# A change to a kernel

A Trainium2 kernel in Tile for eight cores. Each change is traced through the code before it is run; then its result is given, and at the end why.

## The inputs

From the reference program:

~~~python
D_MODEL = 1024
BATCH = 1
SEQ = 1024
DEPTH = 1
CHUNK = 64
QBLOCK = 128
MIX_WIDTH = D_MODEL
DIFF_HEADS = 4
DIFF_DH = 64
DIFF_VD = 2 * DIFF_DH
FOX_HEADS = 8
FOX_DH = 64
ROPE_THETA = 500000.0
ROPE_DIM = DIFF_DH // 4
D_FF = ((8 * D_MODEL // 3 + 255) // 256) * 256
EPS = 1e-5
NEG = -1e30
DIFF_QK_W = DIFF_HEADS * 2 * DIFF_DH
DIFF_V_W = DIFF_HEADS * DIFF_VD
FOX_W = FOX_HEADS * FOX_DH
PROJ_W = 2 * DIFF_QK_W + DIFF_V_W + 3 * FOX_W + FOX_HEADS
SPLITS = (DIFF_QK_W,
          2 * DIFF_QK_W,
          2 * DIFF_QK_W + DIFF_V_W,
          2 * DIFF_QK_W + DIFF_V_W + FOX_W,
          2 * DIFF_QK_W + DIFF_V_W + 2 * FOX_W,
          2 * DIFF_QK_W + DIFF_V_W + 3 * FOX_W)
MIX_WIDTH_2 = D_MODEL
CONV_A_WIDTH = D_MODEL // 4
CONV_A_K = 3
CONV_B_WIDTH = D_MODEL // 4
CONV_B_K = 31
SB_HEAD_DIM = 64
SB_HEADS = (MIX_WIDTH_2 - CONV_A_WIDTH - CONV_B_WIDTH) // SB_HEAD_DIM
SB_WIDTH = SB_HEADS * SB_HEAD_DIM
SB_BLOCK = 128
D_FF_2 = 4 * D_MODEL
def setup_float32(seed=0):
    out = dict(first_inputs(seed))
    for name, value in second_inputs(seed + 1).items():
        if name != "x":
            out[name + "_2"] = value
    return out
def setup_float32(seed=0):
    import zlib
    import numpy as np
    out = dict(_drawn_inputs(seed))
    spreads = {}
    factors = {'lam_q2': 2.773,
     'subln_g': 3.939,
     'norm2_g': 3.525,
     'g_attn_2': 3.025,
     'b_conv_b_2': 22.937,
     'ln_b_g_2': 64.0,
     'ln_b_b_2': 64.0,
     'g_ffn_2': 11.287,
     'g_final_2': 8.032}
    for name, (base, spread) in spreads.items():
        noise = np.random.default_rng([zlib.crc32(name.encode()), seed]).standard_normal(out[name].shape)
        drawn = base * np.exp(spread * noise) if base else spread * noise
        out[name] = __import__('jax').numpy.asarray(drawn.astype(out[name].dtype))
    for name, factor in factors.items():
        out[name] = (out[name] * factor).astype(out[name].dtype)
    return out
def setup_inputs():
    return {k: jnp.asarray(v).astype(jnp.bfloat16) for k, v in setup_float32(0).items()}
~~~

## The kernel

This version passes the check below. Parts that the changes do not touch are left out, as marked.

~~~python
import contextlib
import struct
import ml_dtypes
import numpy as np
import concourse.bass as bass
from concourse import mybir
AX = ("core_a", "core_b", "hbm")
A = mybir.AluOpType
F = mybir.ActivationFunctionType
BF = mybir.dt.bfloat16
F32 = mybir.dt.float32
# ... lines 12 to 18 stand in the diff
        "w_gate": (None, None, AX),
        "w_up": (None, None, AX),
        "w_down": (None, AX, None),
        "w_ff1_2": (None, None, AX),
        "w_ff2_2": (None, AX, None),
    }
def _const_bf():
    i = np.arange(128)
    ident = np.eye(128)
    mask_d = np.where((i[None, :] // 64) <= (i[:, None] // 64), 0.0, NEG)
    mask_f = np.where(i[None, :] <= i[:, None], 0.0, NEG)
    mask_s = np.where(i[:, None] < i[None, :], 0.0, NEG)
    mask_dt = mask_d.T
    mask_ft = mask_f.T
    neg_u = np.where(i[:, None] >= i[None, :], -1.0, 0.0)
    neg_1 = -np.ones((128, 128))
    ones_d = np.full((128, 128), 1.0 / 1024)
# ... lines 36 to 44 left out
    return np.concatenate(
        [ident, mask_d, mask_f, mask_s, neg_u, neg_1, ones_d, rm, mask_dt, mask_ft, dm, hot.reshape(128, 64)], axis=1
# ... lines 47 to 50 left out
def _const_f32():
# ... lines 52 to 66 left out
    return np.concatenate([tri, ones], axis=1), np.concatenate([c, s], axis=1).astype(np.float16)
def kernel(tc, ins, outs):
    with contextlib.ExitStack() as st:
        st.enter_context(tc.manual_schedule())
        _kernel(tc, ins, outs, st)
# ... lines 72 to 78 stand in the diff
    later_d = nc.inline_tensor(_const_later(), name="later_const")
    rope_d = nc.inline_tensor(np.ascontiguousarray(rope_np), name="rope_const")
    pool = st.enter_context(tc.sbuf_pool(name="sb", bufs=1))
    wk = st.enter_context(tc.sbuf_pool(name="wk", bufs=2))
    s1c = contextlib.ExitStack()
    s1 = s1c.enter_context(tc.sbuf_pool(name="s1", bufs=1))
    pp = st.enter_context(tc.psum_pool(name="pp", bufs=8))
    def ps(shape=(128, 512), dt=F32):
        return pp.tile(list(shape), dt, name="ps", tag="ps")
# ... lines 88 to 91 left out
    rD = pool.tile([128, 8, 128], HF, name="rD")
    rF = pool.tile([128, 8, 64], HF, name="rF")
    rC = pool.tile([128, 8, 64], HF, name="rC")
    rO = pool.tile([128, 8, 64], HF, name="rO")
    rs = [pool.tile([128, 8, 512], BF, name="rs%d" % h) for h in range(2)]
    xs = s1.tile([128, 1024], BF, name="xs")
# ... lines 98 to 103 stand in the diff
    dm = cb[:, 1280:1312]
    hot = cb[:, 1312:1376].rearrange("p (a b) -> p a b", a=8)
    eps1 = pool.tile([128, 4], F32, name="eps1")
    nc.vector.memset(eps1[:, 0:1], 1e-5)
    nc.vector.memset(eps1[:, 1:2], 1e-6)
    nc.vector.memset(eps1[:, 2:3], -0.5)
    e5, e6, mhalf = eps1[:, 0:1], eps1[:, 1:2], eps1[:, 2:3]
    warm = pool.tile([128, 1], F32, name="warm")
    nc.scalar.activation(warm[:], e5, F.Sqrt)
    prm = pool.tile([56, 128], BF, name="prm")
# ... lines 114 to 117 left out
    rope = s1.tile([128, 2, 2, 512], HF, name="rope")
# ... lines 119 to 123 left out
    wi = ins["w_in"][0].rearrange("(c p) n -> p c n", p=128)
    wqk = pool.tile([128, 8, 256], BF, name="wqk", tag="wqk")
    wv = pool.tile([128, 8, 193], BF, name="wv", tag="wv")
    for j, base in enumerate((0, 512, 1536, 2048)):
        nc.sync.dma_start(out=wqk[:, :, j * 64 : (j + 1) * 64], in_=wi[:, :, bass.ds(pid * 64 + base, 64)])
    for b0 in (0, 64):
# ... lines 130 to 135 stand in the diff
            shared_outs=[hT1[:], h2T[:], rD[:], rF[:], rs[0][:], rs[1][:], rC[:], rO[:]],
            sems=24,
        )
    )
# ... lines 140 to 142 left out
    QdT = s1.tile([128, 8, 2, 64], HF, name="QdT")
    KdT = s1.tile([128, 8, 2, 64], HF, name="KdT")
    QfT = s1.tile([128, 8, 2, 64], HF, name="QfT")
    KfT = s1.tile([128, 8, 2, 64], HF, name="KfT")
    V = s1.tile([128, 8, 194], HF, name="V")
    wcr = s1.tile([35, 32], BF, name="wcr")
    nc.gpsimd.memset(wcr[:], 0.0)
    for t in (QdT, KdT, QfT, KfT):
        nc.gpsimd.memset(*fill(t[64:128].rearrange("p r a t -> p (r a t)"), 0))
# ... lines 152 to 162 stand in the diff
        if n:
            w = ps()
            for _ in range(n):
                nc.tensor.matmul(w[:], lhsT=ident, rhs=cb[:, 0:512], start=True, stop=True)
    identh = pool.tile([128, 128], HF, name="identh")
    gcol1 = pool.tile([128, 8], F32, name="gcol1")
    g1 = gcol1[:]
    sq0 = s1.tile([128, 1024], BF, name="sq0")
    ss0 = pool.tile([128, 1], F32, name="ss0")
    nc.scalar.activation(sq0[:], xs[:], F.Square, accum_out=ss0[:])
    r0 = pool.tile([128, 1], F32, name="r0")
    nc.scalar.activation(r0[:], ss0[:], F.Sqrt, bias=e5, scale=1.0 / 1024)
    nc.vector.tensor_copy(identh[:], ident)
    identh = identh[:]
    nc.vector.reciprocal(r0[:], r0[:])
    hx = s1.tile([128, 1024], HF, name="hx")
    nc.vector.tensor_scalar(out=hx[:], in0=xs[:], scalar1=r0[:], scalar2=None, op0=A.mult)
    pg1 = ps((128, 512), BF)
    nc.tensor.transpose(pg1[:, 0:8], prm[0:8, :], ident[0:8, 0:8])
    nc.vector.tensor_copy(gcol1[:], pg1[:, 0:8])
    pt = ps((128, 8, 128), HF)
    for c in range(8):
        nc.tensor.transpose(pt[:, c, :], hx[:, c * 128 : (c + 1) * 128], identh)
    for h in range(2):
# ... lines 187 to 201 stand in the diff
        load_g(k)
    nc.sync.dma_start(out=rows[:, 0:128], in_=ins["subln_g"][:, :])
    nc.sync.dma_start(out=rows[:, 128:384], in_=ins["b_conv_b_2"][:, :])
    nc.sync.dma_start(out=rows[:, 384:640], in_=ins["ln_b_g_2"][:, :])
    nc.sync.dma_start(out=rows[:, 640:896], in_=ins["ln_b_b_2"][:, :])
    nc.sync.dma_start(out=wcr[0:31, :], in_=ins["w_conv_b_2"][0, :, bass.ds(pid * 32, 32)])
    nc.sync.dma_start(out=wcr[32:35, :], in_=ins["w_conv_a_2"][0, :, bass.ds(pid * 32, 32)])
    xT = pool.tile([128, 8, 128], F32, name="xT", tag="xT")
    pt2 = ps((128, 8, 128), BF)
    for c in range(8):
        nc.tensor.transpose(pt2[:, c, :], xs[:, c * 128 : (c + 1) * 128], ident)
    nc.scalar.copy(xT[:], pt2[:])
    warmup(WARM1)
    def project(h):
        pq = ps()
        for c in range(8):
            nc.tensor.matmul(pq[:], lhsT=wqk[:, c, 0:128], rhs=hT1[:, :, c, h * 64 : h * 64 + 64], start=c == 0, stop=c == 7)
        ra = s1.tile([128, 512], HF, name="ra", tag="ra", bufs=2)
        rb = s1.tile([128, 512], HF, name="rb", tag="rb", bufs=2)
        nc.vector.tensor_tensor(out=ra[:], in0=pq[:], in1=rope[:, 0, h, :], op=A.mult)
        nc.vector.tensor_tensor(out=rb[:], in0=pq[:], in1=rope[:, 1, h, :], op=A.mult)
        pf = ps()
        for c in range(8):
            nc.tensor.matmul(pf[:], lhsT=wqk[:, c, 128:256], rhs=hT1[:, :, c, h * 64 : h * 64 + 64], start=c == 0, stop=c == 7)
        nc.scalar.activation(QfT[0:64, :, h, :], pf[0:64].rearrange("p (r t) -> p r t", r=8), F.Copy, scale=0.125)
        nc.scalar.copy(KfT[0:64, :, h, :], pf[64:128].rearrange("p (r t) -> p r t", r=8))
        pr = ps()
        nc.tensor.matmul(pr[:], lhsT=identh, rhs=ra[:], start=True, stop=False)
        nc.tensor.matmul(pr[:], lhsT=rm, rhs=rb[:], start=False, stop=True)
        nc.scalar.copy(QdT[0:64, :, h, :], pr[0:64].rearrange("p (r t) -> p r t", r=8))
        nc.vector.tensor_copy(KdT[0:64, :, h, :], pr[64:128].rearrange("p (r t) -> p r t", r=8))
    fgc = s1.tile([128, 8], F32, name="fgc")
    def vproj(j):
        pv = ps((128, 2, 256))
        for i in range(2):
            for c in range(8):
                nc.tensor.matmul(
                    pv[:, i, 0:193], lhsT=hT1[:, 2 * j + i, c, :], rhs=wv[:, c, :], start=c == 0, stop=c == 7
                )
        nc.vector.tensor_copy(fgc[:, 2 * j : 2 * j + 2], pv[:, :, 192])
        nc.scalar.copy(V[:, 2 * j : 2 * j + 2, 0:128], pv[:, :, 0:128])
        nc.vector.tensor_copy(V[:, 2 * j : 2 * j + 2, 129:193], pv[:, :, 128:192])
    class Att:
        def __init__(self, n, QT, KT, rows, mask, maskt, vlo, vn, osend):
            self.rows, self.mask, self.maskt, self.vlo, self.vn, self.osend = rows, mask, maskt, vlo, vn, osend
            self.Q, self.K = (t[:].rearrange("p r a t -> p (r a t)") for t in (QT, KT))
            self.mx = s1.tile([128, 8, 2], F32, name="mx" + n)
            self.nm = s1.tile([128, 8, 4], BF, name="nm" + n)
            self.PT = [s1.tile([128, 4 * g + 4, 512], HF, name="PT%d%s" % (g, n), tag="PT%d" % g) for g in range(2)]
        def scores(self, qt):
            n = (qt + 1) * 128
            for k, (lo, hi) in enumerate([(0, min(n, 512))] + ([(512, n)] if n > 512 else [])):
                s = ps()
                last = hi == n
                nc.tensor.matmul(
                    s[:, 0 : hi - lo], lhsT=self.Q[:, qt * 128 : n], rhs=self.K[:, lo:hi], start=True, stop=not last
                )
                if last:
                    nc.tensor.matmul(s[:, hi - lo - 128 : hi - lo], lhsT=ident, rhs=self.mask, start=False, stop=True)
# ... lines 261 to 269 stand in the diff
                nc.tensor.matmul(
                    pm[0:w, k * 128 : k * 128 + 128], lhsT=self.nm[:, 4 * g + k, 4 - w : 4], rhs=ident, start=True, stop=True
                )
            nc.scalar.copy(self.Q[64 : 64 + w, g * 512 : g * 512 + 512], pm[0:w, :])
        def probs(self, g, kts):
            for kt in kts:
                t0, t1 = max(kt * 128, g * 512), g * 512 + 512
                diag = kt >= 4 * g
                p = ps()
                nc.tensor.matmul(
                    p[:, 0 : t1 - t0], lhsT=self.K[:, kt * 128 : kt * 128 + 128], rhs=self.Q[:, t0:t1], start=True, stop=not diag
                )
                if diag:
                    nc.tensor.matmul(p[:, 0:128], lhsT=ident, rhs=self.maskt, start=False, stop=True)
                nc.scalar.activation(self.PT[g][:, kt, t0 - g * 512 : 512], p[:, 0 : t1 - t0], F.Exp)
        def values(self, qt, on_act):
            o = ps()
            vn = self.vn
            for kt in range(qt + 1):
                nc.tensor.matmul(
                    o[:, 0 : vn + 1], lhsT=self.PT[qt // 4][:, kt, (qt % 4) * 128 : (qt % 4) * 128 + 128],
                    rhs=V[:, kt, self.vlo : self.vlo + vn + 1], start=kt == 0, stop=kt == qt,
                )
            rd = s1.tile([128, 1], F32, name="rd", tag="rd", bufs=4)
            nc.vector.reciprocal(rd[:], o[:, vn : vn + 1])
            if on_act:
                nc.scalar.activation(self.osend[:, qt, :], o[:, 0:vn], F.Copy, scale=rd[:])
            else:
                nc.vector.tensor_scalar(out=self.osend[:, qt, :], in0=o[:, 0:vn], scalar1=rd[:], scalar2=None, op0=A.mult)
            return rd
# ... lines 300 to 313 stand in the diff
    wd = pool.tile([128, 3, 1024], BF, name="wd")
    for t in (wo, wg, wu, wd):
        nc.vector.memset(t[0:1, 0, 0:1], 0.0)
    nc.sync.dma_start(out=wo[:], in_=ins["w_out"][0].rearrange("(c p) n -> p c n", p=128))
    nc.sync.dma_start(out=wg[:, :, 0:352], in_=ins["w_gate"][0].rearrange("(c p) n -> p c n", p=128))
    nc.sync.dma_start(out=wu[:], in_=ins["w_up"][0].rearrange("(c p) n -> p c n", p=128))
    nc.sync.dma_start(out=wd[:, 0:2, :], in_=ins["w_down"][0, 0:256].rearrange("(c p) n -> p c n", p=128))
    nc.sync.dma_start(out=wd[0:96, 2, :], in_=ins["w_down"][0, 256:352])
    lams = pool.tile([1, 4], F32, name="lams")
# ... lines 323 to 381 stand in the diff
        out=lams[:, 0:2], in_=lamt[:].rearrange("o (a b) -> o a b", a=2), op=A.add, axis=mybir.AxisListType.X
    )
    nc.scalar.activation(lams[:, 0:2], lams[:, 0:2], F.Exp)
    nc.vector.tensor_tensor(out=lams[:, 2:3], in0=lams[:, 1:2], in1=lams[:, 0:1], op=A.subtract)
    nc.vector.tensor_scalar(out=lams[:, 2:3], in0=lams[:, 2:3], scalar1=-0.2, scalar2=None, op0=A.add)
    af.probs(1, range(2, 6))
    pb = ps()
    nc.tensor.matmul(pb[:, 0:1], lhsT=onesf[0:1, :], rhs=lams[:, 2:3], start=True, stop=True)
    nc.vector.tensor_copy(neglam, pb[:, 0:1])
    bcr = pool.tile([128, 128 + 768], F32, name="bcr")
    for lo, hi in ((0, 512), (512, 896)):
        pb = ps()
        nc.tensor.matmul(pb[:, 0 : hi - lo], lhsT=onesr[:], rhs=rows[:, lo:hi], start=True, stop=True)
        nc.vector.tensor_copy(bcr[:, lo:hi], pb[:, 0 : hi - lo])
    subg = pool.tile([128, 128], F32, name="subg")
    nc.vector.tensor_scalar(out=subg[:], in0=bcr[:, 0:128], scalar1=0.8, scalar2=None, op0=A.mult)
    gcol = pool.tile([128, 48], F32, name="gcol")
    g2, gf, ga2, gff, gfin = (gcol[:, 8 * k : 8 * k + 8] for k in range(1, 6))
    gfa = pool.tile([128, 8], F32, name="gfa")
    gps2 = ps((128, 512), BF)
    nc.tensor.transpose(gps2[:, 0:48], prm[0:48, :], ident[0:48, 0:48])
    nc.vector.tensor_copy(gcol[:], gps2[:, 0:48])
    wcr4 = pool.tile([35, 4, 32], BF, name="wcr4")
    nc.vector.tensor_copy(wcr4[:], wcr[:].unsqueeze(1).to_broadcast([35, 4, 32]))
    pw = ps((128, 1024), BF)
# ... lines 407 to 417 stand in the diff
    w2b = pool.tile([128, 8, 256], BF, name="w2b", tag="wqk")
    w2qk, w2c = w2b[:, :, 0:128], w2b[:, :, 128:256]
    w2v = pool.tile([128, 8, 193], BF, name="w2v", tag="wv")
    nc.sync.dma_start(out=w2qk[:, :, 0:64], in_=wi2[:, :, bass.ds(pid * 64 + 1280, 64)])
    nc.sync.dma_start(out=w2qk[:, :, 64:128], in_=wi2[:, :, bass.ds(pid * 64 + 1792, 64)])
    for j, base in enumerate((256, 512, 768, 1024)):
# ... lines 424 to 445 stand in the diff
        ptm = ps((128, 4, 128), HF)
        for k, ap in enumerate(first):
            nc.tensor.transpose(ptm[:, k, :], ap, identh)
        nc.vector.tensor_copy(mT[:, 0:4], ptm[:])
        pos = [ps((128, 8, 64)) for h in range(2)]
# ... lines 451 to 459 left out
        ptm2 = ps((128, 4, 128), HF)
        for k, ap in enumerate(second):
            nc.tensor.transpose(ptm2[:, k, :], ap, identh)
        nc.vector.tensor_copy(mT[:, 4:6], ptm2[:, 0:2])
        nc.scalar.copy(mT[:, 6:8], ptm2[:, 2:4])
# ... lines 465 to 468 left out
    def squares(v, tag="sqh"):
        sq = wk.tile([128, 8, 64], BF, name="sqh", tag=tag)
        nc.scalar.activation(sq[:], v, F.Square)
        return sq
    def colsum(sq, w=None):
        pn = ps()
        for c in range(8):
            nc.tensor.matmul(pn[:, 0:64], lhsT=ones_d if w is None else w[:, c, :], rhs=sq[:, c, :], start=c == 0, stop=c == 7)
        return pn
    def rstd_of(src, eps=None):
        r = wk.tile([128, 64], F32, name="rstd", tag="rstd", bufs=4)
        if eps is None:
            nc.scalar.activation(r[:], src, F.Sqrt)
        else:
            nc.scalar.activation(r[:], src, F.Sqrt, bias=eps)
        nc.vector.reciprocal(r[:], r[:])
        return r
    def scaled(v, g):
        xg = wk.tile([128, 8, 64], F32, name="xg", tag="xg")
        nc.vector.tensor_tensor(out=xg[:], in0=v, in1=bc(g, 64), op=A.mult)
        return xg
    def times(xg, r, dst):
        nc.vector.tensor_tensor(out=dst, in0=xg[:], in1=r[:].unsqueeze(1).to_broadcast([128, 8, 64]), op=A.mult)
    def halves(x):
        return [x[:, :, h * 64 : h * 64 + 64] for h in range(2)]
    def finish1(pos, x1):
        xs_, rs_ = halves(x1), halves(xT)
        sqs, xgs = [], []
        for h in range(2):
            nc.vector.tensor_tensor(out=xs_[h], in0=pos[h][:], in1=rs_[h], op=A.add)
            sqs.append(squares(xs_[h]))
            if h == 0:
                xgs.append(scaled(xs_[0], g2))
        sums = [colsum(sq) for sq in sqs]
        for h in range(2):
            r = rstd_of(sums[h][:, 0:64], e5)
            hh = wk.tile([128, 8, 64], HF, name="hh", tag="hs")
            times(xgs[h], r, hh[:])
            xchg(
                h2T[:, h].rearrange("p r c t -> p r (c t)"), hh[:].rearrange("p c t -> p (c t)"), 4 + h,
                repeat="R p f -> S p R f",
            )
            if h == 0:
                xgs.append(scaled(xs_[1], g2))
    x1T = out_proj(
        wo, [mix[:, h, :] for h in range(4)],
# ... lines 515 to 517 left out
    warmup(WARM2)
# ... lines 519 to 522 left out
    wB = pool.tile([128, 8, 32], BF, name="wB")
    wA = pool.tile([96, 32], BF, name="wA")
    def later_parameters():
        nc.vector.tensor_tensor(out=gfa[:], in0=gf, in1=ga2, op=A.mult)
        nc.vector.tensor_scalar(out=lngb[:], in0=bcr[:, 384:896], scalar1=0.5, scalar2=None, op0=A.mult)
        nc.vector.tensor_tensor(out=gf2[:], in0=gf, in1=gf, op=A.mult)
        for c in range(8):
            nc.vector.tensor_scalar(out=gw[:, c, :], in0=ones_d, scalar1=gf2[:, c : c + 1], scalar2=None, op0=A.mult)
        for i in range(4):
            b = slice(32 * i, 32 * i + 32)
            nc.vector.tensor_scalar(
                out=wcf[b, 0:8], in0=wct[b, 0:32].rearrange("p (j i) -> p j i", i=4)[:, :, i],
                scalar1=0.5, scalar2=None, op0=A.mult,
# ... lines 536 to 538 left out
        for j in range(8):
            nc.vector.tensor_scalar(out=wB[:, j, :], in0=dm, scalar1=wcf[:, j : j + 1], scalar2=None, op0=A.mult)
        nc.vector.tensor_scalar(out=wA[:], in0=dm[0:96], scalar1=wcf[0:96, 8:9], scalar2=None, op0=A.mult)
    def down(fp, w, act, ks, h, sem, hooks):
        snd = fp.tile([128, 2, 8, 4, 64], BF, name="snd", tag="snd")
        for m in range(8):
            pd = ps()
            for k, kn in enumerate(ks):
                nc.tensor.matmul(
                    pd[:], lhsT=w[0:kn, k, m * 128 : m * 128 + 128], rhs=act[0:kn, k, :], start=k == 0, stop=k == len(ks) - 1
                )
            dst, src = snd[:, m // 4, :, m % 4, :], pd[:].rearrange("p (r t) -> p r t", r=8)
            if m % 2 or h:
                nc.scalar.copy(dst, src)
            else:
                nc.vector.tensor_copy(dst, src)
            if m % 4 == 3:
                q = m // 4
                xchg(
                    rs[h][:, :, 256 * q : 256 * q + 256], snd[:, q].rearrange("p s m t -> p s (m t)"), sem + q,
                    rearrange="R p S f -> S p R f",
                )
            if m in hooks:
                hooks[m]()
    def reduce_pe(h, resT, dst, r2=None):
        for q in range(2):
# ... lines 565 to 570 left out
            if r2 is None:
                nc.vector.tensor_tensor(out=d, in0=pr[:], in1=res, op=A.add)
            else:
                nc.vector.tensor_tensor(out=d, in0=pr[:], in1=r2[:].unsqueeze(1).to_broadcast([128, 4, 64]), op=A.mult)
                nc.vector.tensor_tensor(out=d, in0=d, in1=res, op=A.add)
    class ReduceSteps:
# ... lines 577 to 579 left out
        def steps(self, lo, hi):
            d = self.dst.rearrange("p m t -> p (m t)")
            n = self.split
            for eng, a, b in ((nc.vector, 0, n), (nc.gpsimd, n, 512)):
                if a == b:
                    continue
                for r in range(lo, hi):
                    if r < 7:
                        first = rs[self.h][:, 0, a:b] if r == 0 else d[:, a:b]
                        eng.tensor_tensor(out=d[:, a:b], in0=first, in1=rs[self.h][:, r + 1, a:b], op=A.add)
            if hi == 8:
                if self.r2 is not None:
                    nc.vector.tensor_tensor(
                        out=self.dst, in0=self.dst, in1=self.r2[:].unsqueeze(1).to_broadcast([128, 8, 64]), op=A.mult
                    )
                nc.vector.tensor_tensor(
                    out=self.dst, in0=self.dst, in1=self.resT[:, :, self.h * 64 : self.h * 64 + 64], op=A.add
                )
    x2n = pool.tile([128, 8, 128], F32, name="x2n")
    x2h = [wk.tile([128, 8, 64], F32, name="x2h%d" % h, tag="x2h") for h in range(2)]
    mid = [{}, {}]
    def mid_a(h):
        mid[h]["sq"] = squares(x2h[h][:])
        xga = wk.tile([128, 8, 64], F32, name="xga", tag="xga")
        nc.vector.tensor_tensor(out=xga[:], in0=x2h[h][:], in1=bc(gfa[:], 64), op=A.mult)
        mid[h]["xga"] = xga
    def mid_b(h):
        sq = mid[h]["sq"]
        mid[h]["p1"], mid[h]["p2"] = colsum(sq), colsum(sq, gw)
    def mid_c(h):
        p1, p2 = mid[h]["p1"], mid[h]["p2"]
        u = wk.tile([128, 64], F32, name="u", tag="u")
        nc.vector.tensor_scalar(out=u[:], in0=p1[:, 0:64], scalar1=1e-6, scalar2=1e-11, op0=A.mult, op1=A.add)
        nc.vector.tensor_tensor(out=u[:], in0=u[:], in1=p2[:, 0:64], op=A.add)
        hh = wk.tile([128, 8, 64], HF, name="hh", tag="hs")
        times(mid[h]["xga"], rstd_of(u[:]), hh[:])
        xchg(hT1[:, :, :, h * 64 : h * 64 + 64], hh[:], 10 + h, repeat="R p c t -> S p R c t")
        r1 = wk.tile([128, 64], F32, name="rstd", tag="rstd", bufs=4)
        nc.scalar.activation(r1[:], p1[:, 0:64], F.Sqrt, bias=e5)
        mid[h]["r1"] = r1
    def mid_d(h):
        r1 = mid[h]["r1"]
        nc.vector.reciprocal(r1[:], r1[:])
        times(scaled(x2h[h][:], gf), r1, x2n[:, :, h * 64 : h * 64 + 64])
    fpc = contextlib.ExitStack()
    fp = fpc.enter_context(tc.sbuf_pool(name="fp", bufs=2, reuse_waits="tile"))
    red0 = ReduceSteps(0, x1T, x2h[0][:])
    for h in range(2):
        act = fp.tile([128, 4, 512], BF, name="act", tag="act")
        for m, mm in enumerate((128, 128, 96)):
            pg, pu = ps(), ps()
# ... lines 631 to 638 left out
            sg = fp.tile([128, 512], F32, name="sg", tag="sg")
            nc.scalar.activation(sg[0:mm], pg[0:mm], F.Silu)
            nc.vector.tensor_tensor(out=act[0:mm, m, :], in0=sg[0:mm], in1=pu[0:mm], op=A.mult)
            if h == 0 and m == 0:
                later_parameters()
            if h == 0 and m == 1:
                wo2 = pool.tile([128, 8, 1024], BF, name="wo2", tag="wo")
                wf2 = pool.tile([128, 4, 1024], BF, name="wf2")
                for t in (wo2, wf2):
                    nc.vector.memset(t[0:1, 0, 0:1], 0.0)
                nc.sync.dma_start(out=wo2[:], in_=ins["w_out_2"][0].rearrange("(c p) n -> p c n", p=128))
                nc.sync.dma_start(out=wf2[:], in_=ins["w_ff2_2"][0].rearrange("(c p) n -> p c n", p=128))
            if h == 1 and m:
                red0.steps(4 * m - 4, 4 * m)
            if h == 1 and m == 2:
                wf1 = pool.tile([128, 8, 512], BF, name="wf1", tag="wff1")
                nc.sync.dma_start(out=wf1[:], in_=ins["w_ff1_2"][0].rearrange("(c p) n -> p c n", p=128))
        if h == 0:
            down(fp, wd, act, (128, 128, 96), h, 6, {})
        else:
            down(
                fp, wd, act, (128, 128, 96), h, 8,
# ... lines 661 to 663 left out
    warmup(WARM3)
# ... lines 665 to 678 left out
    nc.gpsimd.memset(us[:, 0:2], 0.0)
    nc.gpsimd.memset(bs[:, 0:30], 0.0)
    nc.gpsimd.memset(us[:, 1024:1026], 0.0)
# ... lines 682 to 689 stand in the diff
            nc.tensor.matmul(pq[:], lhsT=w2qk[:, c, :], rhs=hT1[:, :, c, h * 64 : h * 64 + 64], start=c == 0, stop=c == 7)
        nc.scalar.activation(Q2T[0:64, :, h, :], pq[0:64].rearrange("p (r t) -> p r t", r=8), F.Copy, scale=0.125)
        nc.vector.tensor_copy(K2T[0:64, :, h, :], pq[64:128].rearrange("p (r t) -> p r t", r=8))
        pcx = ps()
# ... lines 694 to 696 left out
        nc.scalar.activation(th[:], pcx[96:128], F.Tanh, scale=0.5)
        ac = s3.tile([32, 512], F32, name="ac", tag="ac")
        nc.scalar.copy(ac[:], pcx[0:32])
        nc.vector.scalar_tensor_tensor(
            out=ga0[:, :, h, :], in0=th[:].rearrange("p (r t) -> p r t", r=8), scalar=1.0,
            in1=pcx[64:96].rearrange("p (r t) -> p r t", r=8), op0=A.add, op1=A.mult,
        )
        nc.vector.tensor_tensor(
            out=u0[:, :, h, :], in0=pcx[32:64].rearrange("p (r t) -> p r t", r=8),
# ... lines 706 to 713 stand in the diff
    def vproj2(j):
        pv = ps((128, 4, 128))
        for i in range(4):
# ... lines 717 to 726 left out
    def zmat(p, g, sb, stop):
# ... lines 728 to 732 left out
        if diag:
            nc.tensor.matmul(p[:, 0:128], lhsT=ident, rhs=mask_s, start=False, stop=stop)
        return t0, t1
    def softplus(g, sbs):
        for sb in sbs:
            p = ps()
            t0, t1 = zmat(p, g, sb, True)
            nc.scalar.activation(Lt[g][:, sb, t0 - g * 512 : 512], p[:, 0 : t1 - t0], F.Softplus)
    def suffixes(g):
        pz = ps()
# ... lines 743 to 749 left out
        nc.vector.scalar_tensor_tensor(out=lo, in0=pz[0:8, :], scalar=60000.0, in1=hi, op0=A.min, op1=A.subtract)
    def weights(g, sbs):
        for sb in sbs:
            p = ps()
            t0, t1 = zmat(p, g, sb, False)
            nc.tensor.matmul(p[:, 0 : t1 - t0], lhsT=neg_u, rhs=Lt[g][:, sb, t0 - g * 512 : 512], start=False, stop=True)
            nc.scalar.activation(aT[g][:, sb, t0 - g * 512 : 512], p[:, 0 : t1 - t0], F.Exp)
    oS = s3.tile([128, 8, 64], HF, name="oS")
    def values2(j):
        po = ps((128, 2, 256))
# ... lines 760 to 780 left out
    for j in range(2):
        pcv = ps((128, 4, 128))
# ... lines 783 to 790 left out
        nc.vector.tensor_tensor(
            out=cs[:, 4 * j : 4 * j + 4, 0:32], in0=pcv[:, :, 0:32], in1=ab[:, 4 * j : 4 * j + 4, :], op=A.mult
        )
# ... lines 794 to 803 stand in the diff
        in1=bcr[:, 128:384].rearrange("p (r c) -> p r c", r=8), op=A.add,
    )
    bst = pool.tile([128, 6], F32, name="bst")
# ... lines 807 to 810 left out
    nc.vector.tensor_scalar(out=rl[:], in0=mv[:, 1:2], scalar1=1e-5, scalar2=None, op0=A.add)
    nc.gpsimd.tensor_tensor(out=rl[:], in0=rl[:], in1=mhalf, op=A.pow)
    nc.vector.tensor_scalar(out=gb[:], in0=gb[:], scalar1=mv[:, 0:1], scalar2=rl[:], op0=A.subtract, op1=A.mult)
    nc.vector.tensor_tensor(out=gb[:], in0=gb[:], in1=lngb[:, 0:256], op=A.mult)
    nc.vector.tensor_tensor(out=gb[:], in0=gb[:], in1=lngb[:, 256:512], op=A.add)
    tb_ = pool.tile([128, 256], F32, name="tb_")
    nc.scalar.activation(tb_[:], gb[:], F.Tanh)
    mix2 = pool.tile([128, 512], HF, name="mix2")
    nc.vector.scalar_tensor_tensor(out=mix2[:, 256:512], in0=tb_[:], scalar=1.0, in1=gb[:], op0=A.add, op1=A.mult)
# ... lines 820 to 823 left out
    nc.scalar.activation(warm[:], mv[:, 1:2], F.Sqrt)
    s3c.close()
    h4T = h2T[:].rearrange("p a r c t -> p a (r c t)").bitcast(BF).rearrange("p a (r c t) -> p a r c t", r=8, c=8)
    warmup(WARM0)
    r2s = []
    def finish2(pos, x3):
        xs_, rs_ = halves(x3), halves(x2n)
        for h in range(2):
            xb = wk.tile([128, 8, 64], BF, name="xb", tag="hs")
            nc.vector.tensor_tensor(out=xb[:], in0=pos[h][:], in1=rs_[h], op=A.add)
            xchg(
                h4T[:, h].rearrange("p r c t -> p r (c t)"), xb[:].rearrange("p c t -> p (c t)"), 14 + h,
                repeat="R p f -> S p R f",
            )
        for h in range(2):
            nc.vector.tensor_tensor(out=xs_[h], in0=pos[h][:], in1=rs_[h], op=A.add)
        sums = [colsum(squares(xs_[h])) for h in range(2)]
        for h in range(2):
            r2 = pool.tile([128, 64], F32, name="r2_%d" % h)
            nc.vector.tensor_scalar(out=r2[:], in0=sums[h][:, 0:64], scalar1=1e-6, scalar2=None, op0=A.add)
            nc.vector.reciprocal(r2[:], r2[:])
# ... lines 845 to 849 left out
    )
    warmup(WARM2)
    x4h = [wk.tile([128, 8, 64], F32, name="x4h%d" % h, tag="x2h") for h in range(2)]
# ... lines 853 to 895 stand in the diff
                    pg[:], lhsT=wf1[:, c, m * 128 : m * 128 + 128], rhs=h4T[:, h, :, c, :], start=c == 0, stop=c == 7
                )
            rl_ = fp.tile([128, 512], F32, name="rl_", tag="sg")
            nc.scalar.activation(rl_[:], pg[:], F.Relu)
            nc.vector.tensor_tensor(out=act[:, m, :], in0=rl_[:], in1=rl_[:], op=A.mult)
# ... lines 901 to 916 stand in the diff
~~~

## The check

Each version is built for the chip and then run in the instruction-level simulator with its race detector on. The run must end, and the outputs must be finite and agree with the reference within bounds. A version can fail by a data race, a semaphore race, a deadlock, NaN or inf, wrong values, a read of memory that it has not written, or a refusal by the build. The simulator fills memory that was never written with NaN and refuses most reads of bytes that still belong to an earlier tile. Tile gives a tile its slot at its first write; tiles of one tag take their slots in the order in which the code first writes them, while other ready work may be reordered; a deadlock over slots is found when the kernel is built. The race detector takes semaphore waits and drains, with what follows from them, as order. Queue order serves between TensorE's matmuls and transposes, except in the row-tile case below; on another engine it does not order a compute instruction's write after an earlier compute instruction's read, whatever the distance. It also counts as data races, when nothing orders them, two engines on one PSUM bank and 32-partition quadrant, reads included; two matmuls from different row tiles of one tiling mode into one bank and quadrant; and two Pool instructions in which different Q7 cores both read or both write the same 16 partitions, the cores being counted from each operand's start partition. A wait on an engine's compute instruction covers its earlier compute instructions. Most reads of SBUF or PSUM bytes last written under another tensor's name are refused, padding included.

## Change 1, to the kernel above

~~~diff
--- before.py
+++ after.py
@@ -12,7 +12,7 @@
 HF = mybir.dt.float16
 GROUPS = [list(range(8))]
 NEG = -1e30
-WARM0, WARM1, WARM2, WARM3 = 4, 9, 8, 8
+WARM0, WARM1, WARM2, WARM3 = 4, 12, 14, 8
 def input_shard_spec():
     return {
         "x": (None, AX, None),
@@ -72,7 +72,6 @@
 def _kernel(tc, ins, outs, st):
     nc = tc.nc
     out = outs[0]
-    pid = nc.partition_id()
     cb_d = nc.inline_tensor(_const_bf(), name="cb_const")
     tri_np, rope_np = _const_f32()
     cf_d = nc.inline_tensor(np.ascontiguousarray(tri_np), name="cf_const")
@@ -98,6 +97,7 @@
     nc.sync.dma_start(out=xs[:], in_=ins["x"][0])
     cb = pool.tile([128, 10 * 128 + 96], BF, name="cb")
     nc.scalar.dma_start(out=cb[:], in_=cb_d[:, :])
+    pid = nc.partition_id()
     ident, mask_d, mask_f, mask_s, neg_u, neg_1, ones_d, rm, mask_dt, mask_ft = (
         cb[:, k * 128 : (k + 1) * 128] for k in range(10)
     )
@@ -130,6 +130,7 @@
         nc.sync.dma_start(
             out=rope[b0 : b0 + 16], in_=rope_d[b0 : b0 + 16, :].rearrange("p (a h t) -> p a h t", a=2, h=2)
         )
+    nc.sync.dma_start(out=wv[:, :, 0:128], in_=wi[:, :, bass.ds((pid // 2) * 128 + 1024, 128)])
     cc = st.enter_context(
         tc.collective(
             replica_groups=GROUPS,
@@ -152,11 +153,11 @@
     nc.gpsimd.memset(V[:, :, 128:129], 1.0)
     nc.gpsimd.memset(V[:, :, 193:194], 1.0)
     nc.gpsimd.memset(KdT[64:65], 1.0)
-    nc.gpsimd.memset(QfT[64:67], 1.0)
+    nc.gpsimd.memset(QfT[64:66], 1.0)
     pre = s1.tile([128, 8], F32, name="pre")
     nc.gpsimd.memset(pre[:, 0:1], 0.0)
-    c3 = s1.tile([128, 8, 4], BF, name="c3")
-    nc.gpsimd.memset(c3[:, :, 3], 1.0)
+    c3 = s1.tile([128, 8, 3], HF, name="c3")
+    nc.gpsimd.memset(c3[:, :, 2], 1.0)
     def bc(c, n):
         return c.unsqueeze(2).to_broadcast([128, 8, n])
     def warmup(n):
@@ -187,15 +188,15 @@
         hs = wk.tile([128, 8, 64], HF, name="hs", tag="hs")
         nc.vector.tensor_tensor(out=hs[:], in0=pt[:, :, h * 64 : h * 64 + 64], in1=bc(g1, 64), op=A.mult)
         xchg(hT1[:, :, :, h * 64 : h * 64 + 64], hs[:], h, repeat="R p c t -> S p R c t")
-    nc.vector.memset(wv[0:1, 0, 0:1], 0.0)
+    nc.vector.memset(wv[0:1, 0, 128:129], 0.0)
+    nc.vector.memset(wv[0:1, 0, 192:193], 0.0)
     cf = pool.tile([128, 256], F32, name="cf")
     tri, onesf = cf[:, 0:128], cf[:, 128:256]
     rows = s1.tile([1, 128 + 768 + 256 + 8], BF, name="rows")
+    nc.sync.dma_start(out=wv[:, :, 128:192], in_=wi[:, :, bass.ds(pid * 64 + 2560, 64)])
+    nc.sync.dma_start(out=wv[:, :, 192:193], in_=wi[:, :, bass.ds(pid + 3072, 1)])
     nc.sync.dma_start(out=cf[:], in_=cf_d[:, :])
     nc.sync.dma_start(out=rows[:, 1152:1153], in_=ins["b_f"][:, bass.ds(pid, 1)])
-    nc.sync.dma_start(out=wv[:, :, 0:128], in_=wi[:, :, bass.ds((pid // 2) * 128 + 1024, 128)])
-    nc.sync.dma_start(out=wv[:, :, 128:192], in_=wi[:, :, bass.ds(pid * 64 + 2560, 64)])
-    nc.sync.dma_start(out=wv[:, :, 192:193], in_=wi[:, :, bass.ds(pid + 3072, 1)])
     for k, n in enumerate(("lam_q1", "lam_q2", "lam_k1", "lam_k2")):
         nc.sync.dma_start(out=rows[:, 896 + 64 * k : 960 + 64 * k], in_=ins[n][:, :])
     for k in range(1, 6):
@@ -261,9 +262,10 @@
                 nc.vector.tensor_reduce(
                     out=self.mx[:, qt, k : k + 1], in_=s[:, 0 : hi - lo], op=A.max, axis=mybir.AxisListType.X, negate=True
                 )
-        def maxrow(self, g):
+        def rowmax(self, g):
             r = slice(4 * g, 4 * g + 4)
             nc.vector.tensor_tensor(out=self.nm[:, r, 3], in0=self.mx[:, r, 0], in1=self.mx[:, r, g], op=A.min)
+        def maxrow(self, g):
             pm = ps()
             w = self.rows
             for k in range(4):
@@ -300,14 +302,13 @@
     oD = s1.tile([128, 8, 128], HF, name="oD")
     oF = s1.tile([128, 8, 64], HF, name="oF")
     ad = Att("d", QdT, KdT, 1, mask_d, mask_dt, 0, 128, oD)
-    af = Att("f", QfT, KfT, 4, mask_f, mask_ft, 129, 64, oF)
+    af = Att("f", QfT, KfT, 3, mask_f, mask_ft, 129, 64, oF)
     nc.gpsimd.memset(ad.nm[:], 1.0)
     nc.gpsimd.memset(af.nm[:], 1.0)
     onesr = pool.tile([1, 128], BF, name="onesr")
     nc.gpsimd.memset(onesr[:], 1.0)
     project(0)
-    for j in range(4):
-        vproj(j)
+    project(1)
     wo = pool.tile([128, 8, 1024], BF, name="wo", tag="wo")
     wg = pool.tile([128, 8, 512], BF, name="wg", tag="wff1")
     wu = pool.tile([128, 8, 352], BF, name="wu")
@@ -323,59 +324,69 @@
     lamb = pool.tile([128, 2], F32, name="lamb")
     neglam, negbf = lamb[:, 0:1], lamb[:, 1:2]
     nc.vector.tensor_copy(lams[:, 3:4], rows[:, 1152:1153])
+    vproj(0)
+    ad.scores(0)
+    ad.scores(1)
+    vproj(1)
+    ad.scores(2)
     pb = ps()
     nc.tensor.matmul(pb[:, 0:1], lhsT=onesf[0:1, :], rhs=lams[:, 3:4], start=True, stop=True)
     nc.vector.tensor_scalar(out=negbf, in0=pb[:, 0:1], scalar1=-1.0, scalar2=None, op0=A.mult)
+    ad.scores(3)
+    ad.rowmax(0)
+    vproj(2)
+    ad.scores(4)
+    ad.maxrow(0)
+    vproj(3)
     sp = s1.tile([128, 8], F32, name="sp")
     nc.scalar.activation(sp[:], fgc[:], F.Softplus, scale=-1.0, bias=negbf)
-    project(1)
+    ad.probs(0, range(0, 2))
+    ad.scores(5)
     nc.vector.tensor_tensor_scan(
         out=pre[:, 1:8], data0=onesf[:, 0:7], data1=sp[:, 0:7], initial=0.0, op0=A.mult, op1=A.add
     )
+    ad.probs(0, range(2, 4))
     pc = ps()
     nc.tensor.matmul(pc[:, 0:8], lhsT=tri, rhs=sp[:], start=True, stop=False)
     nc.tensor.matmul(pc[:, 0:8], lhsT=onesf, rhs=pre[:], start=False, stop=True)
-    cr = s1.tile([128, 2, 8], F32, name="cr")
     nc.vector.tensor_copy(c3[:, :, 0], pc[:, 0:8])
-    nc.vector.tensor_tensor(out=cr[:, 0], in0=pc[:, 0:8], in1=c3[:, :, 0], op=A.subtract)
-    nc.vector.tensor_copy(c3[:, :, 1], cr[:, 0])
-    nc.vector.tensor_tensor(out=cr[:, 1], in0=cr[:, 0], in1=c3[:, :, 1], op=A.subtract)
-    nc.vector.tensor_copy(c3[:, :, 2], cr[:, 1])
-    for qt in range(5):
-        ad.scores(qt)
+    nc.vector.tensor_tensor(out=c3[:, :, 1], in0=pc[:, 0:8], in1=c3[:, :, 0], op=A.subtract)
+    ad.scores(6)
     for g in range(2):
         pk = ps()
         for k in range(4):
-            nc.tensor.matmul(pk[0:4, k * 128 : k * 128 + 128], lhsT=c3[:, 4 * g + k, :], rhs=ident, start=True, stop=True)
-        nc.scalar.copy(af.K[64:68, g * 512 : g * 512 + 512], pk[0:4, :])
-    ad.maxrow(0)
-    ad.scores(5)
-    ad.probs(0, range(0, 4))
-    ad.scores(6)
+            nc.tensor.matmul(pk[0:3, k * 128 : k * 128 + 128], lhsT=c3[:, 4 * g + k, :], rhs=ident, start=True, stop=True)
+        nc.scalar.copy(af.K[64:67, g * 512 : g * 512 + 512], pk[0:3, :])
     ad.scores(7)
+    ad.rowmax(1)
     af.scores(0)
     af.scores(1)
     ad.maxrow(1)
     af.scores(2)
+    ad.probs(1, range(0, 2))
     af.scores(3)
-    ad.probs(1, range(0, 2))
+    af.rowmax(0)
+    ad.probs(1, range(2, 3))
+    af.scores(4)
     af.maxrow(0)
-    af.scores(4)
-    ad.probs(1, range(2, 5))
-    af.scores(5)
-    ad.probs(1, range(5, 8))
+    ad.probs(1, range(3, 5))
     for qt in range(4):
         ad.values(qt, True)
+    af.scores(5)
+    ad.probs(1, range(5, 7))
+    af.probs(0, range(0, 2))
     af.scores(6)
-    af.probs(0, range(0, 4))
+    ad.probs(1, range(7, 8))
+    af.probs(0, range(2, 4))
     af.scores(7)
+    af.rowmax(1)
+    af.maxrow(1)
     for qt in range(4, 8):
-        ad.values(qt, True)
+        ad.values(qt, qt % 2 == 0)
     xchg(rD[:], oD[:], 2, rearrange="R p S f -> S p R f")
-    af.maxrow(1)
+    af.probs(1, range(0, 2))
     for qt in range(4):
-        af.values(qt, qt % 2 == 0)
-    af.probs(1, range(0, 2))
+        af.values(qt, False)
     lamt = s1.tile([1, 128], F32, name="lamt")
     nc.vector.tensor_tensor(out=lamt[:], in0=rows[:, 896:1024], in1=rows[:, 1024:1152], op=A.mult)
     nc.vector.tensor_reduce(
@@ -407,11 +418,27 @@
     nc.tensor.transpose(pw[:, 0:35], wcr4[:].rearrange("p a b -> p (a b)"), ident[0:35, 0:35])
     wct = pool.tile([128, 35], F32, name="wct")
     nc.vector.tensor_copy(wct[:], pw[:, 0:35])
+    rDv = rD[:].rearrange("p (h m) f -> p h m f", m=2)
+    od = pool.tile([128, 4, 128], F32, name="od")
+    nc.vector.scalar_tensor_tensor(
+        out=od[:], in0=rDv[:, :, 1, :], scalar=neglam, in1=rDv[:, :, 0, :], op0=A.mult, op1=A.add
+    )
     af.probs(1, range(6, 8))
+    sqd = pool.tile([128, 4, 128], F32, name="sqd")
+    nc.scalar.activation(sqd[:], od[:], F.Square)
+    ssd = pool.tile([128, 4], F32, name="ssd")
+    nc.vector.tensor_reduce(out=ssd[:], in_=sqd[:], op=A.add, axis=mybir.AxisListType.X)
+    nc.vector.tensor_scalar(out=ssd[:], in0=ssd[:], scalar1=1.0 / 128, scalar2=1e-5, op0=A.mult, op1=A.add)
+    nc.gpsimd.tensor_tensor(out=ssd[:], in0=ssd[:], in1=mhalf.to_broadcast([128, 4]), op=A.pow)
+    mix = pool.tile([128, 4, 128], HF, name="mix")
     for qt in range(4, 8):
         rdl = af.values(qt, qt % 2 == 0)
     xchg(rF[:], oF[:], 3, rearrange="R p S f -> S p R f")
     nc.scalar.activation(warm[:], rdl[:], F.Sqrt)
+    for h in range(4):
+        nc.vector.scalar_tensor_tensor(
+            out=mix[:, h, :], in0=od[:, h, :], scalar=ssd[:, h : h + 1], in1=subg[:], op0=A.mult, op1=A.mult
+        )
     s1c.close()
     warmup(WARM0)
     wi2 = ins["w_in_2"][0].rearrange("(c p) n -> p c n", p=128)
@@ -424,22 +451,6 @@
         nc.sync.dma_start(out=w2c[:, :, j * 32 : (j + 1) * 32], in_=wi2[:, :, bass.ds(pid * 32 + base, 32)])
     nc.sync.dma_start(out=w2v[:, :, 0:64], in_=wi2[:, :, bass.ds(pid * 64 + 2304, 64)])
     nc.sync.dma_start(out=w2v[:, :, 64:96], in_=wi2[:, :, bass.ds(pid * 32, 32)])
-    rDv = rD[:].rearrange("p (h m) f -> p h m f", m=2)
-    od = pool.tile([128, 4, 128], F32, name="od")
-    nc.vector.scalar_tensor_tensor(
-        out=od[:], in0=rDv[:, :, 1, :], scalar=neglam, in1=rDv[:, :, 0, :], op0=A.mult, op1=A.add
-    )
-    sqd = pool.tile([128, 4, 128], F32, name="sqd")
-    nc.scalar.activation(sqd[:], od[:], F.Square)
-    ssd = pool.tile([128, 4], F32, name="ssd")
-    nc.vector.tensor_reduce(out=ssd[:], in_=sqd[:], op=A.add, axis=mybir.AxisListType.X)
-    nc.scalar.activation(ssd[:], ssd[:], F.Sqrt, bias=e5, scale=1.0 / 128)
-    nc.vector.reciprocal(ssd[:], ssd[:])
-    mix = pool.tile([128, 4, 128], HF, name="mix")
-    for h in range(4):
-        nc.vector.scalar_tensor_tensor(
-            out=mix[:, h, :], in0=od[:, h, :], scalar=ssd[:, h : h + 1], in1=subg[:], op0=A.mult, op1=A.mult
-        )
     def out_proj(w, first, second, resT, after, name, tag, ptag):
         mT = pool.tile([128, 8, 128], HF, name=ptag, tag=ptag)
         x1 = pool.tile([128, 8, 128], F32, name=name, tag=tag)
@@ -682,8 +693,6 @@
     nc.gpsimd.memset(bs[:, 1020:1056], 0.0)
     u0 = s3.tile([32, 8, 2, 64], HF, name="u0")
     ga0 = s3.tile([32, 8, 2, 64], HF, name="ga0")
-    for c in range(8):
-        nc.vector.tensor_scalar(out=wf1[:, c, :], in0=wf1[:, c, :], scalar1=gff[:, c : c + 1], scalar2=None, op0=A.mult)
     def project2(h):
         pq = ps()
         for c in range(8):
@@ -706,8 +715,6 @@
             in1=ac[:].rearrange("p (r t) -> p r t", r=8), op=A.mult,
         )
     project2(0)
-    mid_d(0)
-    mid_d(1)
     project2(1)
     V2 = s3.tile([128, 8, 64], HF, name="V2")
     ab = s3.tile([128, 8, 32], F32, name="ab")
@@ -794,10 +801,14 @@
     xchg(rC[:], cs[:], 12, rearrange="R p S f -> S p R f")
     suffixes(1)
     weights(0, range(4))
+    mid_d(0)
+    mid_d(1)
     values2(0)
     weights(1, range(4))
     values2(1)
     weights(1, range(4, 8))
+    for c in range(8):
+        nc.vector.tensor_scalar(out=wf1[:, c, :], in0=wf1[:, c, :], scalar1=gff[:, c : c + 1], scalar2=None, op0=A.mult)
     gb = pool.tile([128, 256], F32, name="gb")
     nc.vector.tensor_tensor(
         out=gb[:].rearrange("p (r c) -> p r c", r=8), in0=rC[:, :, 32:64],
@@ -853,43 +864,44 @@
     fin = [{}, {}]
     def fin_a(h):
         fin[h]["sq"] = squares(x4h[h][:])
-        fin[h]["xg"] = scaled(x4h[h][:], gfin)
+        xb = wk.tile([128, 8, 64], BF, name="xb", tag="hs")
+        nc.vector.tensor_tensor(out=xb[:], in0=x4h[h][:], in1=bc(gfin, 64), op=A.mult)
+        fin[h]["xb"] = xb
     def fin_b(h):
-        fin[h]["p"] = colsum(fin[h]["sq"])
-    def fin_c(h):
-        hh = wk.tile([128, 8, 64], HF, name="hh", tag="hs")
-        times(fin[h]["xg"], rstd_of(fin[h]["p"][:, 0:64], e6), hh[:])
-        fin[h]["hh"] = hh
+        pn = ps()
+        for c in range(8):
+            nc.tensor.matmul(pn[0:64, 0:1], lhsT=fin[h]["sq"][:, c, :], rhs=ones_d[:, 0:1], start=c == 0, stop=c == 7)
+        r = wk.tile([64, 1], F32, name="rfin", tag="rfin")
+        nc.scalar.activation(r[:], pn[0:64, 0:1], F.Sqrt, bias=e6[0:64])
+        nc.vector.reciprocal(r[:], r[:])
+        fin[h]["r"] = r
     outv = out[0].rearrange("(r a t) d -> a t r d", a=2, t=64)
     yb = [
         b.bitcast(BF).rearrange("p (r d) -> p r d", r=8)
         for b in (hT1[0:64].rearrange("p a b c -> p (a b c)"), h2T[0:64].rearrange("p a b c d -> p (a b c d)"))
     ]
     def fin_d(h):
-        hh = fin[h]["hh"]
         for q in range(h + 1):
             n = 8 // (h + 1)
-            py = ps((128, 1024), HF)
+            py = ps((128, 1024), BF)
             for c in range(n):
-                nc.tensor.transpose(py[0:64, c * 128 : c * 128 + 128], hh[:, q * n + c, :], identh)
+                nc.tensor.transpose(py[0:64, c * 128 : c * 128 + 128], fin[h]["xb"][:, q * n + c, :], ident)
+            if q == 0:
+                fin_b(h)
             y = wk.tile([64, n * 128], BF, name="y%d" % h, tag="y%d" % h, bufs=h + 1)
-            nc.vector.tensor_copy(y[:], py[0:64, 0 : n * 128])
+            if q == 0:
+                nc.vector.tensor_scalar(out=y[:], in0=py[0:64, 0 : n * 128], scalar1=fin[h]["r"][:], scalar2=None, op0=A.mult)
+            else:
+                nc.scalar.activation(y[:], py[0:64, 0 : n * 128], F.Copy, scale=fin[h]["r"][:])
             ys = yb[h][:, :, q * n * 128 : (q + 1) * n * 128]
             xchg(ys, y[:], 18 + 2 * h + q, repeat="R p f -> S p R f")
-            if h:
-                nc.sync.dma_start(out=outv[1][:, :, q * n * 128 : (q + 1) * n * 128], in_=ys)
-    def store0():
-        nc.gpsimd.tensor_copy(yb[0][0:1, 0, 0:1], yb[0][0:1, 0, 0:1])
-        nc.sync.dma_start(out=outv[0], in_=yb[0])
+            nc.sync.dma_start(out=outv[h][:, :, q * n * 128 : (q + 1) * n * 128], in_=ys)
     fpc = contextlib.ExitStack()
     fp = fpc.enter_context(tc.sbuf_pool(name="fp2", bufs=2, reuse_waits="tile"))
     red0 = ReduceSteps(0, x3T, x4h[0][:], r2s[0], 320)
     for h in range(2):
         act = fp.tile([128, 4, 512], BF, name="act", tag="act")
         for m in range(4):
-            if h == 1 and m == 3:
-                fin_b(0)
-                fin_c(0)
             pg = ps()
             for c in range(8):
                 nc.tensor.matmul(
@@ -901,16 +913,15 @@
             if h == 1 and m == 1:
                 red0.steps(0, 3)
             if h == 1 and m == 2:
-                red0.steps(3, 8)
+                red0.steps(3, 6)
+            if h == 1 and m == 3:
+                red0.steps(6, 8)
                 fin_a(0)
         if h == 0:
             down(fp, wf2, act, (128,) * 4, h, 16, {})
         else:
-            fin_d(0)
-            down(fp, wf2, act, (128,) * 4, h, 22, {7: store0})
+            down(fp, wf2, act, (128,) * 4, h, 22, {3: lambda: fin_d(0)})
     fpc.close()
     reduce_pe(1, x3T, x4h[1][:], r2s[1])
     fin_a(1)
-    fin_b(1)
-    fin_c(1)
     fin_d(1)
~~~

### Trace

1. Hunks in order.
- WARM1 and WARM2 grow.
- `pid` is taken after the `xs` and `cb` loads.
- The load of `wv[:, :, 0:128]` moves ahead of `tc.collective`; the two other `wv` loads move up, behind two one-element memsets.
- `c3` becomes [128, 8, 3] fp16, `cr` goes, and Fox uses 3 extra rows instead of 4.
- `maxrow` splits into `rowmax` and `maxrow`.
- The attention schedule is reordered over `s1` tags PT0 and PT1 and the 8 PSUM slots.
- The `od`/`ssd`/`mix` block moves ahead of `s1c.close()`, with Pool `pow` in place of Sqrt and reciprocal.
- `wf1` scaling and `mid_d` move later.
- The final norm is redone: `xb` in bf16, `pn` [64, 1], `rfin`, scaling after the transpose, hook at m=3, `store0` gone.

2. Warm-up and `pid`. `warmup(n)` takes one `ps()` and writes it n times from `cb` with start and stop set; nobody reads it, so a larger n adds only time. The first printed use of `pid` is the `wqk` load, after its new place. Lines 88 to 91 are unseen and lie earlier. A function body there would look `pid` up when called, so nothing printed reads it too soon.

3. `wv`. Does a memset damage the early load? The load covers columns 0:128; the memsets write 128 and 192 of partition 0, and the loads of 128:192 and 192:193 follow them and cover those bytes. Columns 0 to 192 are all loaded before `vproj(0)`.

4. Fox rows. Q rows 64:128 are zeroed, then `QfT[64:66]` is set to 1.0, leaving row 66 at 0. K rows come from `af.K[64:67, ...] = pk[0:3]`, that is high part, low part, 1.0. Before `maxrow`, a score is q·k + high + low + 0·1. In `maxrow`, w = 3 and the lhsT is `nm[:, 4g+k, 1:4]`, which gives (1, 1, -max) to Q rows 64 to 66. Row 67 is zero on both sides. The algebra holds.

5. Is the two-part split precise enough? c is a running sum of at most 1024 softplus terms, in the hundreds for ordinary gate values. At 700 the fp16 step is 0.5, so the remainder is at most 0.25 and its own rounding is about 1e-4. The range is far below 65504. `out=c3[:, :, 1], in0=pc, in1=c3[:, :, 0]` has one PSUM input, which VectorE allows. The matmul mixes fp16 `c3` with bf16 `ident`; the passing code already pairs `lhsT=rm` (bf16) with `rhs=rb` (fp16). The copy to fp16 K rows is exact for both parts.

6. Inputs of the reordered scores. `project(0)` and `project(1)` both precede `ad.scores(0)`, whose columns 0:128 hold both halves a = 0 and 1. `fgc` columns 0:8 are written by `vproj(0..3)`, and `sp` comes after `vproj(3)` and after `negbf`. The scan then reads `sp[:, 0:7]`, and `pc` reads `pre` complete: column 0 from the memset, 1:8 from the scan.

7. Maxima. `ad.rowmax(0)` follows scores 0 to 3 and reads `mx[:, 0:4, 0]` twice, which is written. `ad.rowmax(1)` follows scores 4 to 7; each has n > 512, so `mx[.., 1]` exists. `ad.maxrow(0)` runs before `scores(5)`: could it alter later scores? It writes Q columns 0:512, while scores 5 reads Q columns 640:768. For Fox, `rowmax(0)` follows scores 3, `maxrow(0)` precedes `af.probs(0, ...)`, and `maxrow(1)` precedes `af.probs(1, ...)`.

8. PT slots. `s1` has bufs=1 and tag `PT%d` is shared by d and f, so `PT0f` needs `PT0d` finished. `ad.values(0..3)`, its last readers, stand before `af.probs(0, range(0, 2))`. For PT1, `ad.probs(1)` covers 0:2, 2:3, 3:5, 5:7 and 7:8; `ad.values(4..7)` follow, and only then `af.probs(1, range(0, 2))`. No cycle. The Fox ranges 0:2, 2:6 and 6:8 make 8. `values(qt)` reads kt ≤ qt at columns (qt%4)*128, which lie at or right of the written start: kt=5, qt=5 starts at 128 in both.

9. PSUM slots. Each score, prob or value tile has its readers emitted directly after its matmuls, and these readers wait on no later PSUM tile, so the eight slots turn over. Different tiles hold different banks.

10. Block moved before `s1c.close()`. `neglam` and `subg` are written above it. `rD` is received through `xchg(rD[:], oD[:], 2, ...)`, issued earlier on every core. VectorE may wait there for the peers, but each peer's send precedes its own wait, so no cycle forms. `ssd` becomes sum/128 + 1e-5, then `pow` with -0.5: the same value as before. GpSimd touches SBUF only. `mhalf.to_broadcast([128, 4])` widens a [128, 1] operand, and column 2 of `eps1` is memset. The Pool result goes to VectorE's `mix`, with Tile supplying the wait. The space total cannot be formed from the printed lines.

11. `mid_d` later. It reads `r1` in tag rstd with bufs=4. `mid_c(0)` and `mid_c(1)` take exactly four tiles, and no printed line takes a fifth before the new place. `x4h` reuses tag x2h but is first written in the last FFN's `red0.steps` and in the `reduce_pe` after it, both after `mid_d`. `x2n` is first read in `finish2`, later. `wf1` is scaled once and first read in the last FFN.

12. Final norm. For h=0, `py` is [128, 1024] bf16, 2048 bytes, one bank; eight transposes of `xb[:, c, :]` [128, 64] fill [64, 1024], bf16 in and out. `pn[0:64, 0:1]` sums sq/1024 over 8 chunks with tokens on partitions, so `r` [64, 1] lines up with `y`. `fin_b` runs at q = 0, before either use of `r`. At h=1, q=1, ACT Copy takes `scale=r`, the form already used in `values`. The bias `e6[0:64]` has matching partitions. bf16 rounding of x·g adds about 2^-9 relative error, the same scale as the output's rounding.

13. Reduction and slots. `red0` runs (0,3), (3,6), (6,8): r = 0 to 6 once each, and `hi == 8` once, before `fin_a(0)`. `xb` shares tag hs (two slots, same size), and finish2's holders release on their sends. `sq` of h=0 is consumed at m=3, before `fin_a(1)`.

14. Exchange and store. Semaphore indices are 16, 17, 22, 18, 23, 20, 21: distinct and below 24. Does exchange 18 overwrite a peer's live `hT1`? Its readers fed the earlier exchanges whose results this core has already used, and the send is now later than before. `store0` delayed the store through a Pool copy; is that wait lost? The DMA reads `ys` itself, so Tile's dependency on the received bytes applies, as with the existing h=1 store. All eight ranks fill `yb[0][:, r, :]`. A queue held on 18 waits only for sends the peers issue without needing this core's 23, so no deadlock.

15. Weighing. No fault was found. The riskiest new access is the direct store of `yb[0]`; it is closed by `in_=ys`, the very bytes `xchg(ys, ...)` fills. Small doubt remains over space, the unseen `xchg`, and the tolerance. The forecast is a pass.

Verdict before the run: it passes the check (chance of passing: 86 in 100).

### Result

The version passed the check.

## Why change 1 passed

A near version deadlocked:

~~~text
concourse.bass_interp.DeadlockException: Deadlock detected!
Tile PT0f_257 (needed by I-578, InstActivation from kernel.py::286) is waiting for a slot of tag 'PT0' of pool 's1' (bufs=1); all of that tag's slots are held by PT0d_253.
Tile ps_628 (needed by I-629, InstMatmult from kernel.py::291) is waiting for a slot of tag 'ps' (without tag= or offset=, a tile's tag is its name) of pool 'pp' (bufs=8); all of that tag's slots are held by ps_575, ps_579, ps_590, ps_594, ps_598, ps_610, ps_615, ps_621.
If the tiles on a line above must be live at the same time, raise bufs= for their tag or give some of them another tag.
[cut]
~~~

From that version to this one:

~~~diff
--- before.py
+++ after.py
@@ -371,4 +371,6 @@
     af.maxrow(0)
     ad.probs(1, range(3, 5))
+    for qt in range(4):
+        ad.values(qt, True)
     af.scores(5)
     ad.probs(1, range(5, 7))
@@ -379,6 +381,4 @@
     af.scores(7)
     af.rowmax(1)
-    for qt in range(4):
-        ad.values(qt, True)
     af.maxrow(1)
     for qt in range(4, 8):
~~~

The riskiest place is the reordered attention schedule. Pool `s1` has bufs=1, and tag `PT%d` gives `PT0d` and `PT0f` one slot. `PT0f` is first written by the Exp in `af.probs(0, range(0, 2))`; it can take the slot only after the last readers of `PT0d`, the matmuls in `ad.values(0..3)`. Here the loop `for qt in range(4): ad.values(qt, True)` stands ahead of that call, so those readers can take their `o = ps()` tiles first.

The near version had that loop after `af.rowmax(1)`, behind both `af.probs(0, ...)` calls. Its message shows the cycle: I-578, an InstActivation, waits for the PT0 slot held by `PT0d_253`, while I-629, an InstMatmult, waits for one of eight `ps` slots, all held. Lines 286 and 291 of that version are the Exp in `probs` and the matmul in `values`, so I-629 belongs to `ad.values`, which must finish before `PT0d` is released. The message lists the eight holders only by number. Counted on from I-578 in the order of the code, they are five tiles of `probs` and the three `o` tiles of `ad.values(0..2)`, and I-629 opens `ad.values(3)`. All eight are read by the stopped Exp or by ScalarE instructions written after it; the score tiles, which VectorE reads, are not among them.

The deciding rule comes from the code (shared tag, bufs=1, `pp` bufs=8, and `tc.manual_schedule()`, under which each engine issues its instructions in the order written) and the stated Tile slot rule; the message confirms it. The kernel before the change also ran `ad.values(0..3)` before `af.probs(0, range(0, 4))`. For PT1, `ad.values(4..7)` precede `af.probs(1, range(0, 2))`.

The trace in hindsight. The forecast was right. Step 8 decided it: it put the last readers of `PT0d` before the first write of `PT0f`, and checked PT1 likewise. Step 9's sentence that readers "wait on no later PSUM tile" holds in this order and depends on step 8; the near version shows such a wait. 

Guesses and unseen lines: step 5's sum "in the hundreds" rests on unprinted gate values, step 10 formed no space total, and step 14 leans on the unseen `xchg`. The pass settles space, tolerance and the direct store for this simulator and these inputs; the chip was not run.

To carry over. When a schedule change under `tc.manual_schedule()` reorders two phases whose tiles share a tag with bufs=1, check that every reader of the first tile can be issued before the first write of the second, and that those readers can still get PSUM slots.
